# A change to a kernel

A Trainium2 kernel in Tile. Each change is traced through the code before it is run; then its result is given, and at the end why.

## The inputs

From the reference program:

~~~python
D_MODEL = 2048
BATCH = 1
SEQ = 256
DEPTH = 1
D_FF = 5632
FFN_RES_SCALE = 0.5
FOURIER_WIDTH = D_MODEL // 2
FOURIER_GROUPS = 4
FOURIER_GROUP_DIM = FOURIER_WIDTH // FOURIER_GROUPS
LRU_WIDTH = D_MODEL // 2
LRU_HEADS = 8
LRU_HEAD_DIM = LRU_WIDTH // LRU_HEADS
LRU_C = 8.0
N_DIRECTIONS = 2
CONV_WIDTH = 4
CONV_PAD_LEFT = 2
CONV_PAD_RIGHT = CONV_WIDTH - 1 - CONV_PAD_LEFT
N_BRANCHES = 2
IN_WIDTH = FOURIER_WIDTH + 2 * LRU_WIDTH + N_BRANCHES * D_MODEL
RMS_EPS = 1e-6
kernel_name = 'hybrid_fnet_rglru_macaron_encoder'
_drawn_inputs = setup_inputs
def setup_inputs(seed: int = 0) -> dict:
    key = jax.random.key(seed)
    ks = jax.random.split(key, 24)
    L, D, F = DEPTH, D_MODEL, D_FF
    H, Hd = LRU_HEADS, LRU_HEAD_DIM
    def nrm(k, shape, fan_in):
        return jax.random.normal(k, shape, jnp.float32) * (fan_in ** -0.5)
    def gain(k, shape):
        return 1.0 + 0.01 * jax.random.normal(k, shape, jnp.float32)
    def bias(k, shape):
        return 0.01 * jax.random.normal(k, shape, jnp.float32)
    a_c = jax.random.uniform(ks[14], (L, N_DIRECTIONS, H, Hd), jnp.float32, 0.9, 0.999)
    s_lam = a_c ** (1.0 / LRU_C)
    lru_lambda = jnp.log(s_lam) - jnp.log1p(-s_lam)
    return {
        'x': jax.random.normal(ks[0], (BATCH, SEQ, D), jnp.float32),
        'ffn1_norm': gain(ks[1], (L, D)),
        'ffn1_w_gate': nrm(ks[2], (L, D, F), D),
        'ffn1_w_up': nrm(ks[3], (L, D, F), D),
        'ffn1_w_down': nrm(ks[4], (L, F, D), F),
        'mix_norm': gain(ks[5], (L, D)),
        'w_in': nrm(ks[6], (L, D, IN_WIDTH), D),
        'b_gates': bias(ks[7], (L, N_BRANCHES, D)),
        'conv_w': nrm(ks[8], (L, CONV_WIDTH, LRU_WIDTH), CONV_WIDTH),
        'conv_b': bias(ks[9], (L, LRU_WIDTH)),
        'lru_wa': nrm(ks[10], (L, N_DIRECTIONS, H, Hd, Hd), Hd),
        'lru_ba': bias(ks[11], (L, N_DIRECTIONS, H, Hd)),
        'lru_wx': nrm(ks[12], (L, N_DIRECTIONS, H, Hd, Hd), Hd),
        'lru_bx': bias(ks[13], (L, N_DIRECTIONS, H, Hd)),
        'lru_lambda': lru_lambda,
        'proj_a': nrm(ks[15], (L, FOURIER_WIDTH, D), FOURIER_WIDTH),
        'proj_b': nrm(ks[16], (L, LRU_WIDTH, D), LRU_WIDTH),
        'w_out': nrm(ks[17], (L, D, D), D),
        'ffn2_norm': gain(ks[18], (L, D)),
        'ffn2_w_gate': nrm(ks[19], (L, D, F), D),
        'ffn2_w_up': nrm(ks[20], (L, D, F), D),
        'ffn2_w_down': nrm(ks[21], (L, F, D), F),
        'final_norm': gain(ks[22], (D,)),
    }
def setup_inputs(seed=0):
    import zlib
    import numpy as np
    out = dict(_drawn_inputs(seed))
    spreads = {}
    factors = {'ffn1_norm': 8.0,
     'mix_norm': 23.437,
     'b_gates': 46.238,
     'lru_ba': 64.0,
     'lru_bx': 53.038,
     'ffn2_norm': 63.893,
     'final_norm': 32.016,
     'conv_b': 8.0}
    for name, (base, spread) in spreads.items():
        noise = np.random.default_rng([zlib.crc32(name.encode()), seed]).standard_normal(out[name].shape)
        drawn = base * np.exp(spread * noise) if base else spread * noise
        out[name] = __import__('jax').numpy.asarray(drawn.astype(out[name].dtype))
    for name, factor in factors.items():
        out[name] = (out[name] * factor).astype(out[name].dtype)
    return out
~~~

## The kernel

This version passes the check below.

~~~python
from contextlib import ExitStack
import concourse.bass as bass
import concourse.tile as tile
from concourse import mybir
from concourse._compat import with_exitstack
F32 = mybir.dt.float32
F32R = mybir.dt.float32r
AF = mybir.ActivationFunctionType
ALU = mybir.AluOpType
P = 128
T = 256
D = 2048
F = 5632
KD = D // P
KF = F // P
NH = 8
EPS = 1e-6
CH = 16
PC = 8
C_G1, C_GM, C_G2, C_GF = 0, 16, 32, 48
C_BG = 64
C_CW = 96
C_CB = 128
C_BA = 136
C_BX = 152
C_LAM = 168
NPAR = 184
@with_exitstack
def encoder_kernel(ctx: ExitStack, tc, xT, par, tab, gu1, dn1, win, gates_w, proj, wout, gu2, dn2, outT):
    nc = tc.nc
    ACT, DVE = nc.scalar, nc.vector
    const = ctx.enter_context(tc.tile_pool(name="const", bufs=1))
    wraw = ctx.enter_context(tc.tile_pool(name="wraw", bufs=3))
    wspl = ctx.enter_context(tc.tile_pool(name="wspl", bufs=4))
    unit = ctx.enter_context(tc.tile_pool(name="unit", bufs=30))
    work = ctx.enter_context(tc.tile_pool(name="work", bufs=2))
    psum = ctx.enter_context(tc.tile_pool(name="psum", bufs=4, space=bass.MemoryType.PSUM))
    x = const.tile([P, KD, T], F32, name="x")
    pr = const.tile([P, NPAR], F32, name="pr")
    nc.scalar.dma_start(pr, par)
    ones = const.tile([P, P], F32, name="ones")
    DVE.memset(ones, 1.0)
    def unit_tile(dt, shape=(P, 2, 512), name="u"):
        return unit.tile(list(shape), dt, tag="u", name=name)
    def new_ps():
        return psum.tile([P, 2, 512], F32, tag="ps", name="ps")
    def col(c):
        return pr[:, c:c + 1]
    streams = [("gu1", gu1), ("dn1", dn1), ("win", win), ("gates", gates_w), ("proj", proj), ("wout", wout),
               ("gu2", gu2), ("dn2", dn2)]
    chunks, first_piece = [], {}
    for nm, ap in streams:
        first_piece[nm] = len(chunks) * (CH // PC)
        chunks += [ap[c] for c in range(ap.shape[0])]
    NPIECE = len(chunks) * (CH // PC)
    raws, pieces = {}, {}
    st = {"load": 0, "prep": 0}
    def load_upto(c):
        while st["load"] <= min(c, len(chunks) - 1):
            r = wraw.tile([P, CH * P], F32, tag="raw", name="raw")
            if st["load"] == 0:
                for h in range(CH // PC):
                    for j in range(2 * h, 2 * h + 2):
                        nc.scalar.dma_start(x[:, 4 * j:4 * j + 2, :], xT[:, 4 * j:4 * j + 2, :])
                        nc.scalar.dma_start(x[:, 4 * j + 2:4 * j + 4, :], xT[:, 4 * j + 2:4 * j + 4, :])
                    cs = slice(h * PC * P, (h + 1) * PC * P)
                    nc.sync.dma_start(r[:, cs], chunks[0][:, cs])
            else:
                nc.sync.dma_start(r, chunks[st["load"]])
            raws[st["load"]] = r
            st["load"] += 1
    def prep_upto(q):
        while st["prep"] <= min(q, NPIECE - 1):
            i = st["prep"]
            c, h = divmod(i, CH // PC)
            load_upto(c + 2)
            src = raws[c][:, h * PC * P:(h + 1) * PC * P]
            hi = wspl.tile([P, PC * P], F32R, tag="whi", name="whi")
            lo = wspl.tile([P, PC * P], F32R, tag="wlo", name="wlo")
            ACT.copy(hi, src)
            DVE.tensor_tensor(lo, src, hi.bitcast(F32), ALU.subtract)
            pieces[i] = (hi, lo)
            if h == CH // PC - 1:
                del raws[c]
            st["prep"] += 1
    LOOK = 2
    def run_stream(nm, ops, tile0=0):
        base = first_piece[nm] + tile0 // PC
        for q0 in range(0, len(ops), PC):
            q = base + q0 // PC
            prep_upto(q + LOOK)
            hi, lo = pieces.pop(q)
            group = ops[q0:q0 + PC]
            for t, (o, mv, first, last, done) in enumerate(group):
                nc.tensor.matmul(o[:, 0:512], lhsT=hi[:, t * P:(t + 1) * P], rhs=mv(0, 512), start=first, stop=False)
            for t, (o, mv, first, last, done) in enumerate(group):
                nc.tensor.matmul(o[:, 0:256], lhsT=lo[:, t * P:(t + 1) * P], rhs=mv(0, 256), start=False, stop=last)
            for (o, mv, first, last, done) in group:
                if done is not None:
                    done()
    class Pair:
        def __init__(self):
            self.ps = None
        def side(self, i):
            def get():
                if self.ps is None:
                    self.ps = new_ps()
                return self.ps[:, i, :]
            return get
    class Lazy:
        def __init__(self, get):
            self.get, self.v = get, None
        def __getitem__(self, k):
            if self.v is None:
                self.v = self.get()
            return self.v[k]
    def pair_ops(movs0, movs1, done, cut=None):
        pair = Pair()
        sides = [(Lazy(pair.side(0)), movs0), (Lazy(pair.side(1)), movs1)]
        n = len(movs0)
        cut = cut or n
        ops = []
        for k0, k1 in ((0, cut), (cut, n)):
            for i, (o, movs) in enumerate(sides):
                for k in range(k0, k1):
                    ops.append((o, movs[k], k == 0, k == n - 1,
                                (lambda: done(pair.ps)) if i == 1 and k == n - 1 else None))
        return ops
    def mov(tile_, i):
        return lambda a, b: tile_[:, i, a:b]
    def gather(ps, scale=None, name="t"):
        s = work.tile([P, 2, T], F32, tag="s", name="s")
        ACT.copy(s, ps[:, :, 256:512])
        t = work.tile([P, 2, T], F32, tag="t", name=name, bufs=3)
        DVE.tensor_tensor(t, ps[:, :, 0:256], s, ALU.add)
        return t
    def times_r(out, t, R):
        DVE.tensor_tensor(out, t, R.unsqueeze(1).to_broadcast([P, 2, T]), ALU.mult)
    def split_to(src, hi, lo):
        ACT.copy(hi, src)
        DVE.tensor_tensor(lo, src, hi.bitcast(F32), ALU.subtract)
    def gain_split(j, cg, mt):
        for i in range(2):
            k = 2 * j + i
            ACT.activation(mt[:, i, 0:256], x[:, k, :], AF.Copy, scale=col(cg + k))
            DVE.scalar_tensor_tensor(mt[:, i, 256:512], x[:, k, :], col(cg + k),
                                     mt[:, i, 0:256].bitcast(F32), ALU.mult, ALU.subtract)
    def sq_acc(j, acc):
        sq = acc if j == 0 else work.tile([P, 2, T], F32, tag="sq", name="sq", bufs=1)
        ACT.activation(sq, x[:, 2 * j:2 * j + 2, :], AF.Square)
        if j:
            DVE.tensor_tensor(acc, acc, sq, ALU.add)
    def rms_scale(acc):
        ps = new_ps()
        for i in range(2):
            nc.tensor.matmul(ps[:, 0, 0:256], lhsT=ones, rhs=acc[:, i, :], start=i == 0, stop=i == 1)
        ss = work.tile([P, 2, T], F32, tag="s", name="ss")
        ms, sd = ss[:, 0, :], ss[:, 1, :]
        DVE.tensor_scalar(ms, ps[:, 0, 0:256], 1.0 / D, EPS, ALU.mult, ALU.add)
        ACT.activation(sd, ms, AF.Sqrt)
        ye = work.tile([P, 2, T], F32, tag="t", name="ye", bufs=3)
        y, e = ye[:, 0, :], ye[:, 1, :]
        DVE.reciprocal(y, sd)
        DVE.tensor_tensor(e, ms, y, ALU.mult)
        DVE.tensor_tensor(e, e, y, ALU.mult)
        DVE.tensor_scalar(e, e, -0.5, 1.5, ALU.mult, ALU.add)
        R = work.tile([P, T], F32, tag="R", name="R")
        DVE.tensor_tensor(R, y, e, ALU.mult)
        return R
    def new_acc():
        return work.tile([P, 2, T], F32, tag="acc", name="acc")
    def ffn(gu_nm, dn_nm, m, R_get, after):
        G = []
        ops = []
        def gate_up(f):
            def done(ps):
                R = R_get()
                t = gather(ps)
                times_r(t, t, R)
                sl = work.tile([P, T], F32, tag="sl", name="sl")
                ACT.activation(sl, t[:, 0, :], AF.Silu)
                g = work.tile([P, T], F32, tag="g", name="g")
                DVE.tensor_tensor(g, sl, t[:, 1, :], ALU.mult)
                if f % 2 == 0:
                    G.append(unit_tile(F32R, name="G"))
                split_to(g, G[f // 2][:, f % 2, 0:256], G[f // 2][:, f % 2, 256:512])
            movs = [mov(m[k // 2], k % 2) for k in range(KD)]
            return pair_ops(movs, movs, done, KD // 2)
        for f in range(KF):
            ops += gate_up(f)
        run_stream(gu_nm, ops)
        ops = []
        for j in range(KD // 2):
            movs = [mov(G[k // 2], k % 2) for k in range(KF)]
            def done(ps, j=j):
                residual(ps, j, 0.5)
                after(j)
            ops += pair_ops(movs, movs, done)
        run_stream(dn_nm, ops)
    def residual(ps, j, scale):
        xs = x[:, 2 * j:2 * j + 2, :]
        s = work.tile([P, 2, T], F32, tag="s", name="s")
        ACT.activation(s, ps[:, :, 256:512], AF.Copy, scale=scale)
        DVE.tensor_tensor(s, s, xs, ALU.add)
        DVE.scalar_tensor_tensor(xs, ps[:, :, 0:256], scale, s, ALU.mult, ALU.add)
    class Norm:
        def __init__(self, cg):
            self.cg, self.m, self.R, self.acc = cg, [], None, None
        def moving(self, j):
            mt = unit_tile(F32R, name="m")
            gain_split(j, self.cg, mt)
            self.m.append(mt)
        def square(self, j):
            if j == 0:
                self.acc = new_acc()
            sq_acc(j, self.acc)
        def tile_ready(self, j):
            self.moving(j)
            self.square(j)
        def scale(self):
            if self.R is None:
                self.R = rms_scale(self.acc)
            return self.R
    sp8 = const.tile([P, 16], F32, name="sp8")
    nsp8 = const.tile([P, 16], F32, name="nsp8")
    def tables():
        t1h, t1l, tch, tsh = (unit_tile(F32R, name=n) for n in ("t1h", "t1l", "tch", "tsh"))
        tb = unit_tile(F32, name="tb")
        nc.scalar.dma_start(tb, tab)
        ACT.copy(t1h[:, :, 0:256], tb[:, :, 0:256])
        ACT.activation(t1h[:, :, 256:512], tb[:, :, 256:512], AF.Copy, scale=-1.0)
        DVE.tensor_tensor(t1l[:, :, 0:256], tb[:, :, 0:256], t1h[:, :, 0:256].bitcast(F32), ALU.subtract)
        DVE.scalar_tensor_tensor(t1l[:, :, 256:512], tb[:, :, 256:512], -1.0,
                                 t1h[:, :, 256:512].bitcast(F32), ALU.mult, ALU.subtract)
        for src, dst in ((tb[:, :, 0:256], tch), (tb[:, :, 256:512], tsh)):
            split_to(src, dst[:, :, 0:256], dst[:, :, 256:512])
        return t1h, t1l, tch, tsh
    def decay():
        lam = pr[:, C_LAM:C_LAM + 16]
        ab = work.tile([P, 16], F32, tag="sm1", name="ab", bufs=1)
        ACT.activation(ab, lam, AF.Abs)
        ex = work.tile([P, 16], F32, tag="sm2", name="ex", bufs=1)
        ACT.activation(ex, ab, AF.Exp, scale=-1.0)
        dn = work.tile([P, 16], F32, tag="sm3", name="dn", bufs=1)
        DVE.tensor_scalar(dn, ex, 2.0, None, ALU.add)
        DVE.reciprocal(dn, dn)
        z = work.tile([P, 16], F32, tag="sm4", name="z", bufs=1)
        DVE.tensor_tensor(z, ex, dn, ALU.mult)
        z2 = work.tile([P, 16], F32, tag="sm5", name="z2", bufs=1)
        DVE.tensor_tensor(z2, z, z, ALU.mult)
        acc = work.tile([P, 16], F32, tag="sm6", name="pacc", bufs=1)
        DVE.memset(acc, 2.0 / 19)
        for n in range(17, 0, -2):
            DVE.tensor_tensor(acc, acc, z2, ALU.mult)
            DVE.tensor_scalar(acc, acc, 2.0 / n, None, ALU.add)
        DVE.tensor_tensor(acc, acc, z, ALU.mult)
        mx = work.tile([P, 16], F32, tag="sm7", name="mx", bufs=1)
        DVE.tensor_scalar(mx, lam, -1.0, 0.0, ALU.mult, ALU.max)
        DVE.tensor_tensor(mx, mx, acc, ALU.add)
        DVE.tensor_scalar(sp8, mx, 8.0, None, ALU.mult)
        DVE.tensor_scalar(nsp8, mx, -8.0, None, ALU.mult)
    def mix(nm, after):
        m, R_get = nm.m, nm.scale
        movs = [mov(m[k // 2], k % 2) for k in range(KD)]
        zhl, v, vhl, gl, gates, yhl = [], [], [], [], [], []
        def win_pairs(n, done):
            ops = []
            for j in range(n):
                ops += pair_ops(movs, movs, lambda ps, j=j: done(j, ps), KD // 2)
            return ops
        def rec_done(j, ps):
            R = R_get()
            t = gather(ps)
            zp = work.tile([P, 2, 260], F32, tag="zp", name="zp", bufs=1)
            DVE.memset(zp[:, :, 0:2], 0.0)
            DVE.memset(zp[:, :, 258:260], 0.0)
            times_r(zp[:, :, 2:258], t, R)
            if j % 2 == 0:
                v.append(unit_tile(F32, (P, 4, T), name="v"))
            vt = v[j // 2]
            vh = unit_tile(F32R, name="vh")
            for i in range(2):
                h = 2 * j + i
                o = vt[:, 2 * (j % 2) + i, :]
                w = [col(C_CW + 4 * h + k) for k in range(4)]
                ACT.activation(o, zp[:, i, 0:256], AF.Identity, scale=w[0], bias=col(C_CB + h))
                for k in range(1, 4):
                    DVE.scalar_tensor_tensor(o, zp[:, i, k:k + 256], w[k], o, ALU.mult, ALU.add)
            vs = vt[:, 2 * (j % 2):2 * (j % 2) + 2, :]
            split_to(vs, vh[:, :, 0:256], vh[:, :, 256:512])
            vhl.append(vh)
        def four_done(j, ps):
            t = gather(ps)
            times_r(t, t, R_get())
            zt = unit_tile(F32R, name="zt")
            split_to(t, zt[:, :, 0:256], zt[:, :, 256:512])
            zhl.append(zt)
        def gelu_done(j, ps):
            t = gather(ps)
            times_r(t, t, R_get())
            if j % 2 == 0:
                gl.append(unit_tile(F32, (P, 4, T), name="gl"))
            ACT.activation(gl[j // 2][:, 2 * (j % 2):2 * (j % 2) + 2, :], t, AF.Gelu_apprx_tanh)
        def gate_done(d, ps):
            t = gather(ps)
            times_r(t, t, R_get())
            if d % 2 == 0:
                gates.append(unit_tile(F32, (P, 4, T), name="gt"))
            for b in range(2):
                ACT.activation(gates[d // 2][:, 2 * (d % 2) + b, :], t[:, b, :], AF.Sigmoid, bias=col(C_BG + 16 * b + d))
        ahl = []
        def dft_channels(g):
            zt = zhl[g]
            ps = new_ps()
            for b in range(2):
                seq = [(t1h, 0), (t1l, 0), (t1h, 1)]
                n = 0
                for k in range(2):
                    for tabl, lo in seq:
                        nc.tensor.matmul(ps[:, b, :], lhsT=zt[:, k, 256 * lo + b * P:256 * lo + (b + 1) * P],
                                         rhs=tabl[:, k, :], start=n == 0, stop=n == 5)
                        n += 1
            ah = unit_tile(F32R, name="ah")
            al = unit_tile(F32R, name="al")
            split_to(ps, ah, al)
            ahl.append((ah, al))
        def dft_tokens(g):
            ah, al = ahl[g]
            po = new_ps()
            for b in range(2):
                n = 0
                for k in range(2):
                    for half, tabl in ((0, tch), (1, tsh)):
                        c0 = 256 * half + b * P
                        nc.tensor.matmul(po[:, b, :], lhsT=ah[:, k, c0:c0 + P], rhs=tabl[:, k, :], start=n == 0, stop=False)
                        nc.tensor.matmul(po[:, b, 0:256], lhsT=al[:, k, c0:c0 + P], rhs=tabl[:, k, 0:256],
                                         start=False, stop=n == 3)
                        n += 1
            t = gather(po)
            yt = unit_tile(F32R, name="ya")
            split_to(t, yt[:, :, 0:256], yt[:, :, 256:512])
            yhl.append(yt)
        def gelu_dft_done(j, ps):
            gelu_done(j, ps)
            if j < 3:
                dft_channels(j + 1)
            dft_tokens(j)
        ri, us, yb = {}, {}, []
        def lru_gate_done(h, which, ps):
            t = gather(ps)
            if (which, h // 2) not in ri:
                ri[which, h // 2] = unit_tile(F32, (P, 2, 2, T), name="ri")
            o = ri[which, h // 2]
            for d in range(2):
                ACT.activation(o[:, h % 2, d, :], t[:, d, :], AF.Sigmoid, bias=col((C_BA, C_BX)[which] + 2 * h + d))
        def lru_tanh(c):
            for p in (2 * c, 2 * c + 1):
                u = us[p] = unit_tile(F32, (P, 2, 2, T), name="uu")
                for i in range(2):
                    h = 2 * p + i
                    for d in range(2):
                        ACT.activation(u[:, i, d, :], ri[0, p][:, i, d, :], AF.Tanh, scale=sp8[:, 2 * h + d:2 * h + d + 1])
        def lru_exp(c):
            for p in (2 * c, 2 * c + 1):
                r = ri[0, p]
                for i in range(2):
                    h = 2 * p + i
                    for d in range(2):
                        ACT.activation(r[:, i, d, :], r[:, i, d, :], AF.Exp, scale=nsp8[:, 2 * h + d:2 * h + d + 1])
        def lru_root(c):
            for p in (2 * c, 2 * c + 1):
                a, u, ig = (z.rearrange("p a b t -> p (a b t)") for z in (ri[0, p], us[p], ri[1, p]))
                q = unit_tile(F32, (P, 4 * T), name="q")
                DVE.tensor_tensor(q, a, a, ALU.mult)
                DVE.scalar_tensor_tensor(u, q, 1.0, u, ALU.add, ALU.mult)
                ACT.activation(u, u, AF.Sqrt)
                DVE.tensor_tensor(u, u, ig, ALU.mult)
        def lru_scan(p):
            a, u = ri[0, p], us[p]
            vv = v[p // 2][:, 2 * (p % 2):2 * (p % 2) + 2, :]
            DVE.tensor_tensor(u, u, vv.unsqueeze(2).to_broadcast([P, 2, 2, T]), ALU.mult)
            for i in range(2):
                DVE.tensor_tensor_scan(u[:, i, 0, :], a[:, i, 0, :], u[:, i, 0, :], 0.0, ALU.mult, ALU.add)
                DVE.tensor_tensor_scan(u[:, i, 1, ::-1], a[:, i, 1, ::-1], u[:, i, 1, ::-1], 0.0, ALU.mult, ALU.add)
            y = work.tile([P, 2, T], F32, tag="t", name="yr", bufs=3)
            DVE.tensor_tensor(y, u[:, :, 0, :], u[:, :, 1, :], ALU.add)
            DVE.tensor_tensor(y, y, gl[p // 2][:, 2 * (p % 2):2 * (p % 2) + 2, :], ALU.mult)
            yt = unit_tile(F32R, name="yb")
            split_to(y, yt[:, :, 0:256], yt[:, :, 256:512])
            yb.append(yt)
        after_gate = {4: [(lru_tanh, 0)], 5: [(lru_exp, 0)], 6: [(lru_root, 0)], 7: [(lru_scan, 0)], 8: [(lru_scan, 1)],
                      9: [(lru_tanh, 1)], 10: [(lru_exp, 1)], 11: [(lru_root, 1)], 12: [(lru_scan, 2)], 13: [(lru_scan, 3)]}
        def gate_lru_done(d, ps):
            gate_done(d, ps)
            for f, arg in after_gate.get(d, ()):
                f(arg)
        run_stream("win", win_pairs(4, four_done) + win_pairs(4, rec_done), 0)
        t1h, t1l, tch, tsh = tables()
        dft_channels(0)
        run_stream("win", win_pairs(4, gelu_dft_done), 256)
        ops = []
        for d in range(KD):
            ops += pair_ops(movs, movs, lambda ps, d=d: gate_lru_done(d, ps), KD // 2)
            if d < NH:
                mv = [mov(vhl[d // 2], d % 2)]
                for which in range(2):
                    ops += pair_ops(mv, mv, lambda ps, h=d, which=which: lru_gate_done(h, which, ps))
        run_stream("gates", ops)
        mg = []
        ops = []
        for d in range(KD):
            def done(ps, d=d):
                t = gather(ps)
                DVE.tensor_tensor(t, t, gates[d // 2][:, 2 * (d % 2):2 * (d % 2) + 2, :], ALU.mult)
                g = work.tile([P, T], F32, tag="g", name="mgd")
                DVE.tensor_tensor(g, t[:, 0, :], t[:, 1, :], ALU.add)
                if d % 2 == 0:
                    mg.append(unit_tile(F32R, name="mg"))
                split_to(g, mg[d // 2][:, d % 2, 0:256], mg[d // 2][:, d % 2, 256:512])
            ops += pair_ops([mov(yhl[k // 2], k % 2) for k in range(8)], [mov(yb[k // 2], k % 2) for k in range(8)], done)
        run_stream("proj", ops)
        ops = []
        for j in range(KD // 2):
            def done(ps, j=j):
                residual(ps, j, 1.0)
                after(j)
            mvs = [mov(mg[k // 2], k % 2) for k in range(KD)]
            ops += pair_ops(mvs, mvs, done, KD // 2)
        run_stream("wout", ops)
    n1 = Norm(C_G1)
    load_upto(2)
    for j in range(KD // 2):
        n1.moving(j)
        if j % 4 == 0:
            prep_upto(j // 4)
    for j in range(KD // 2):
        n1.square(j)
    decay()
    nm = Norm(C_GM)
    ffn("gu1", "dn1", n1.m, n1.scale, nm.tile_ready)
    n2 = Norm(C_G2)
    mix(nm, n2.tile_ready)
    acc = new_acc()
    ffn("gu2", "dn2", n2.m, n2.scale, lambda j: sq_acc(j, acc))
    R = rms_scale(acc)
    for j in range(KD // 2):
        o = work.tile([P, 2, T], F32, tag="t", name="o", bufs=3)
        for i in range(2):
            k = 2 * j + i
            DVE.scalar_tensor_tensor(o[:, i, :], x[:, k, :], col(C_GF + k), R, ALU.mult, ALU.mult)
        nc.sync.dma_start(outT[:, 2 * j:2 * j + 2, :], o)
def kernel(**inputs):
    import numpy as np
    import concourse.bacc as bacc
    from concourse.bass_utils import run_bass_kernel_spmd
    a = {k: np.asarray(v) for k, v in inputs.items()}
    def tiles(w):
        k, n = w.shape
        return w.reshape(k // P, P, n // P, P).transpose(2, 0, 1, 3)
    def chunked(t):
        t = t.reshape(-1, P, P)
        return np.ascontiguousarray(t.reshape(-1, CH, P, P).transpose(0, 2, 1, 3).reshape(-1, P, CH * P))
    def per_part(v):
        return v.reshape(-1, P).T
    def pairs(t):
        t = t.reshape(-1, 2, 2, KD // 2, P, P)
        return t.transpose(0, 2, 1, 3, 4, 5).reshape(-1, P, P)
    def gate_up(n):
        return chunked(pairs(np.stack([tiles(a[n + "_w_gate"][0]), tiles(a[n + "_w_up"][0])], axis=1)))
    w = a["w_in"][0]
    four, rec, gelu, gts = (tiles(z) for z in np.split(w, [1024, 2048, 3072], axis=1))
    win = chunked(np.concatenate([pairs(four), pairs(rec), pairs(gelu)], axis=0))
    gts = pairs(np.stack([gts[:16], gts[16:]], axis=1)).reshape(16, 32, P, P)
    wa = a["lru_wa"][0].transpose(1, 0, 2, 3)
    wx = a["lru_wx"][0].transpose(1, 0, 2, 3)
    lru = np.concatenate([wa, wx], axis=1)
    gates = chunked(np.concatenate([np.concatenate([gts[:NH], lru], axis=1).reshape(-1, P, P),
                                    gts[NH:].reshape(-1, P, P)], axis=0))
    proj = chunked(np.stack([tiles(a["proj_a"][0]), tiles(a["proj_b"][0])], axis=1))
    cw = a["conv_w"][0].reshape(4, NH, P).transpose(2, 1, 0).reshape(P, 32)
    def heads(v):
        return v[0].reshape(2, NH, P).transpose(2, 1, 0).reshape(P, 16)
    par = np.concatenate([
        per_part(a["ffn1_norm"][0]), per_part(a["mix_norm"][0]), per_part(a["ffn2_norm"][0]), per_part(a["final_norm"]),
        per_part(a["b_gates"][0]), cw, per_part(a["conv_b"][0]),
        heads(a["lru_ba"]), heads(a["lru_bx"]), heads(a["lru_lambda"]),
    ], axis=1)
    n = np.arange(256)
    ang = 2.0 * np.pi * ((n[:, None] * n[None, :]) % 256) / 256.0
    tab = np.concatenate([np.cos(ang), np.sin(ang)], axis=1) / 16.0
    tab = tab.astype(np.float32).reshape(2, P, 512).transpose(1, 0, 2)
    xT = a["x"][0].T.reshape(KD, P, T).transpose(1, 0, 2)
    arrays = {
        "xT": xT, "par": par, "tab": tab,
        "gu1": gate_up("ffn1"), "dn1": chunked(tiles(a["ffn1_w_down"][0])),
        "win": win, "gates_w": gates, "proj": proj, "wout": chunked(pairs(tiles(a["w_out"][0]))),
        "gu2": gate_up("ffn2"), "dn2": chunked(tiles(a["ffn2_w_down"][0])),
    }
    arrays = {k: np.ascontiguousarray(v) for k, v in arrays.items()}
    nc = bacc.Bacc("TRN2", target_bir_lowering=False, num_devices=1, dynamic_dma_scratch_size=1024)
    args = [nc.dram_tensor(k, v.shape, mybir.dt.from_np(v.dtype), kind="ExternalInput").ap() for k, v in arrays.items()]
    out = nc.dram_tensor("outT", (P, KD, T), F32, kind="ExternalOutput").ap()
    with tile.TileContext(nc) as tc:
        encoder_kernel(tc, *args, out)
    r = run_bass_kernel_spmd(nc, [arrays], core_ids=[0])
    got = r.results[0]["outT"]
    return np.ascontiguousarray(got.transpose(2, 1, 0).reshape(1, T, D))
~~~

## The check

Each version is built for the chip and then run in the instruction-level simulator with its race detector on. The run must end, and the outputs must be finite and agree with the reference within bounds. A version can fail by a data race, a semaphore race, a deadlock, NaN or inf, wrong values, a read of memory that it has not written, or a refusal by the build. The simulator fills memory that was never written with NaN and refuses most reads of bytes that still belong to an earlier tile. Tile gives a tile its slot at its first write; tiles of one tag take their slots in the order in which the code first writes them, while other ready work may be reordered; a deadlock over slots is found when the kernel is built.

## Change 1, to the kernel above

~~~diff
--- before.py
+++ after.py
@@ -17,6 +17,8 @@
 EPS = 1e-6
 CH = 16
 PC = 8
+GROUPS1 = [(4, 4)] + [(1, 8)] * 40
+GROUPS2 = [(1, 8)] * 44
 C_G1, C_GM, C_G2, C_GF = 0, 16, 32, 48
 C_BG = 64
 C_CW = 96
@@ -37,9 +39,11 @@
     psum = ctx.enter_context(tc.tile_pool(name="psum", bufs=4, space=bass.MemoryType.PSUM))
     x = const.tile([P, KD, T], F32, name="x")
     pr = const.tile([P, NPAR], F32, name="pr")
-    nc.scalar.dma_start(pr, par)
     ones = const.tile([P, P], F32, name="ones")
     DVE.memset(ones, 1.0)
+    sp8 = const.tile([P, 16], F32, name="sp8")
+    nsp8 = const.tile([P, 16], F32, name="nsp8")
+    ACT.copy(sp8, ones[:, 0:16])
     def unit_tile(dt, shape=(P, 2, 512), name="u"):
         return unit.tile(list(shape), dt, tag="u", name=name)
     def new_ps():
@@ -59,12 +63,16 @@
         while st["load"] <= min(c, len(chunks) - 1):
             r = wraw.tile([P, CH * P], F32, tag="raw", name="raw")
             if st["load"] == 0:
-                for h in range(CH // PC):
-                    for j in range(2 * h, 2 * h + 2):
-                        nc.scalar.dma_start(x[:, 4 * j:4 * j + 2, :], xT[:, 4 * j:4 * j + 2, :])
-                        nc.scalar.dma_start(x[:, 4 * j + 2:4 * j + 4, :], xT[:, 4 * j + 2:4 * j + 4, :])
-                    cs = slice(h * PC * P, (h + 1) * PC * P)
-                    nc.sync.dma_start(r[:, cs], chunks[0][:, cs])
+                nc.sync.dma_start(x[:, 0:2, :], xT[:, 0:2, :])
+                nc.sync.dma_start(pr, par)
+                nc.sync.dma_start(r[:, 0:4 * P], chunks[0][:, 0:4 * P])
+                nc.sync.dma_start(x[:, 2:4, :], xT[:, 2:4, :])
+                nc.sync.dma_start(r[:, 4 * P:8 * P], chunks[0][:, 4 * P:8 * P])
+                nc.sync.dma_start(r[:, 8 * P:16 * P], chunks[0][:, 8 * P:16 * P])
+            elif st["load"] <= 3:
+                c = st["load"]
+                nc.sync.dma_start(r, chunks[c])
+                nc.sync.dma_start(x[:, 4 * c:4 * c + 4, :], xT[:, 4 * c:4 * c + 4, :])
             else:
                 nc.sync.dma_start(r, chunks[st["load"]])
             raws[st["load"]] = r
@@ -77,8 +85,9 @@
             src = raws[c][:, h * PC * P:(h + 1) * PC * P]
             hi = wspl.tile([P, PC * P], F32R, tag="whi", name="whi")
             lo = wspl.tile([P, PC * P], F32R, tag="wlo", name="wlo")
-            ACT.copy(hi, src)
-            DVE.tensor_tensor(lo, src, hi.bitcast(F32), ALU.subtract)
+            for a, b in ((0, 4 * P), (4 * P, 8 * P)) if i == 0 else ((0, 8 * P),):
+                ACT.copy(hi[:, a:b], src[:, a:b])
+                DVE.tensor_tensor(lo[:, a:b], src[:, a:b], hi[:, a:b].bitcast(F32), ALU.subtract)
             pieces[i] = (hi, lo)
             if h == CH // PC - 1:
                 del raws[c]
@@ -91,13 +100,18 @@
             prep_upto(q + LOOK)
             hi, lo = pieces.pop(q)
             group = ops[q0:q0 + PC]
-            for t, (o, mv, first, last, done) in enumerate(group):
-                nc.tensor.matmul(o[:, 0:512], lhsT=hi[:, t * P:(t + 1) * P], rhs=mv(0, 512), start=first, stop=False)
-            for t, (o, mv, first, last, done) in enumerate(group):
+            for t, (o, mv, first, last, done, wide) in enumerate(group):
+                w = hi[:, t * P:(t + 1) * P]
+                if wide:
+                    nc.tensor.matmul(o[:, 0:512], lhsT=w, rhs=mv(0, 512), start=first, stop=False)
+                else:
+                    nc.tensor.matmul(o[:, 0:256], lhsT=w, rhs=mv(0, 256), start=first, stop=False)
+                    nc.tensor.matmul(o[:, 0:256], lhsT=w, rhs=mv(256, 512), start=False, stop=False)
+            for t, (o, mv, first, last, done, wide) in enumerate(group):
                 nc.tensor.matmul(o[:, 0:256], lhsT=lo[:, t * P:(t + 1) * P], rhs=mv(0, 256), start=False, stop=last)
-            for (o, mv, first, last, done) in group:
-                if done is not None:
-                    done()
+            for op in group:
+                if op[4] is not None:
+                    op[4]()
     class Pair:
         def __init__(self):
             self.ps = None
@@ -114,17 +128,20 @@
             if self.v is None:
                 self.v = self.get()
             return self.v[k]
-    def pair_ops(movs0, movs1, done, cut=None):
-        pair = Pair()
-        sides = [(Lazy(pair.side(0)), movs0), (Lazy(pair.side(1)), movs1)]
-        n = len(movs0)
+    def pair_ops(jobs, cut=None, wide=True):
+        n = len(jobs[0][0])
         cut = cut or n
+        sides = []
+        for m0, m1, done in jobs:
+            pair = Pair()
+            for i, movs in enumerate((m0, m1)):
+                last = (lambda done=done, pair=pair: done(pair.ps)) if i else None
+                sides.append((Lazy(pair.side(i)), movs, last))
         ops = []
-        for k0, k1 in ((0, cut), (cut, n)):
-            for i, (o, movs) in enumerate(sides):
-                for k in range(k0, k1):
-                    ops.append((o, movs[k], k == 0, k == n - 1,
-                                (lambda: done(pair.ps)) if i == 1 and k == n - 1 else None))
+        for k0 in range(0, n, cut):
+            for o, movs, done in sides:
+                for k in range(k0, k0 + cut):
+                    ops.append((o, movs[k], k == 0, k == n - 1, done if k == n - 1 else None, wide))
         return ops
     def mov(tile_, i):
         return lambda a, b: tile_[:, i, a:b]
@@ -169,7 +186,7 @@
         return R
     def new_acc():
         return work.tile([P, 2, T], F32, tag="acc", name="acc")
-    def ffn(gu_nm, dn_nm, m, R_get, after):
+    def ffn(gu_nm, dn_nm, m, R_get, after, groups):
         G = []
         ops = []
         def gate_up(f):
@@ -185,9 +202,11 @@
                     G.append(unit_tile(F32R, name="G"))
                 split_to(g, G[f // 2][:, f % 2, 0:256], G[f // 2][:, f % 2, 256:512])
             movs = [mov(m[k // 2], k % 2) for k in range(KD)]
-            return pair_ops(movs, movs, done, KD // 2)
-        for f in range(KF):
-            ops += gate_up(f)
+            return movs, movs, done
+        f = 0
+        for n, cut in groups:
+            ops += pair_ops([gate_up(f + i) for i in range(n)], cut)
+            f += n
         run_stream(gu_nm, ops)
         ops = []
         for j in range(KD // 2):
@@ -195,7 +214,7 @@
             def done(ps, j=j):
                 residual(ps, j, 0.5)
                 after(j)
-            ops += pair_ops(movs, movs, done)
+            ops += pair_ops([(movs, movs, done)])
         run_stream(dn_nm, ops)
     def residual(ps, j, scale):
         xs = x[:, 2 * j:2 * j + 2, :]
@@ -221,8 +240,6 @@
             if self.R is None:
                 self.R = rms_scale(self.acc)
             return self.R
-    sp8 = const.tile([P, 16], F32, name="sp8")
-    nsp8 = const.tile([P, 16], F32, name="nsp8")
     def tables():
         t1h, t1l, tch, tsh = (unit_tile(F32R, name=n) for n in ("t1h", "t1l", "tch", "tsh"))
         tb = unit_tile(F32, name="tb")
@@ -266,7 +283,7 @@
         def win_pairs(n, done):
             ops = []
             for j in range(n):
-                ops += pair_ops(movs, movs, lambda ps, j=j: done(j, ps), KD // 2)
+                ops += pair_ops([(movs, movs, lambda ps, j=j: done(j, ps))], KD // 2)
             return ops
         def rec_done(j, ps):
             R = R_get()
@@ -347,12 +364,11 @@
             dft_tokens(j)
         ri, us, yb = {}, {}, []
         def lru_gate_done(h, which, ps):
-            t = gather(ps)
             if (which, h // 2) not in ri:
                 ri[which, h // 2] = unit_tile(F32, (P, 2, 2, T), name="ri")
             o = ri[which, h // 2]
             for d in range(2):
-                ACT.activation(o[:, h % 2, d, :], t[:, d, :], AF.Sigmoid, bias=col((C_BA, C_BX)[which] + 2 * h + d))
+                ACT.activation(o[:, h % 2, d, :], ps[:, d, 0:256], AF.Sigmoid, bias=col((C_BA, C_BX)[which] + 2 * h + d))
         def lru_tanh(c):
             for p in (2 * c, 2 * c + 1):
                 u = us[p] = unit_tile(F32, (P, 2, 2, T), name="uu")
@@ -394,17 +410,18 @@
             gate_done(d, ps)
             for f, arg in after_gate.get(d, ()):
                 f(arg)
-        run_stream("win", win_pairs(4, four_done) + win_pairs(4, rec_done), 0)
+        run_stream("win", win_pairs(4, four_done), 0)
         t1h, t1l, tch, tsh = tables()
+        run_stream("win", win_pairs(4, rec_done), 128)
         dft_channels(0)
         run_stream("win", win_pairs(4, gelu_dft_done), 256)
         ops = []
         for d in range(KD):
-            ops += pair_ops(movs, movs, lambda ps, d=d: gate_lru_done(d, ps), KD // 2)
+            ops += pair_ops([(movs, movs, lambda ps, d=d: gate_lru_done(d, ps))], KD // 2)
             if d < NH:
                 mv = [mov(vhl[d // 2], d % 2)]
                 for which in range(2):
-                    ops += pair_ops(mv, mv, lambda ps, h=d, which=which: lru_gate_done(h, which, ps))
+                    ops += pair_ops([(mv, mv, lambda ps, h=d, which=which: lru_gate_done(h, which, ps))], wide=False)
         run_stream("gates", ops)
         mg = []
         ops = []
@@ -417,7 +434,7 @@
                 if d % 2 == 0:
                     mg.append(unit_tile(F32R, name="mg"))
                 split_to(g, mg[d // 2][:, d % 2, 0:256], mg[d // 2][:, d % 2, 256:512])
-            ops += pair_ops([mov(yhl[k // 2], k % 2) for k in range(8)], [mov(yb[k // 2], k % 2) for k in range(8)], done)
+            ops += pair_ops([([mov(yhl[k // 2], k % 2) for k in range(8)], [mov(yb[k // 2], k % 2) for k in range(8)], done)])
         run_stream("proj", ops)
         ops = []
         for j in range(KD // 2):
@@ -425,23 +442,23 @@
                 residual(ps, j, 1.0)
                 after(j)
             mvs = [mov(mg[k // 2], k % 2) for k in range(KD)]
-            ops += pair_ops(mvs, mvs, done, KD // 2)
+            ops += pair_ops([(mvs, mvs, done)], KD // 2)
         run_stream("wout", ops)
     n1 = Norm(C_G1)
     load_upto(2)
     for j in range(KD // 2):
         n1.moving(j)
-        if j % 4 == 0:
-            prep_upto(j // 4)
+        if j < 2:
+            prep_upto(j)
     for j in range(KD // 2):
         n1.square(j)
     decay()
     nm = Norm(C_GM)
-    ffn("gu1", "dn1", n1.m, n1.scale, nm.tile_ready)
+    ffn("gu1", "dn1", n1.m, n1.scale, nm.tile_ready, GROUPS1)
     n2 = Norm(C_G2)
     mix(nm, n2.tile_ready)
     acc = new_acc()
-    ffn("gu2", "dn2", n2.m, n2.scale, lambda j: sq_acc(j, acc))
+    ffn("gu2", "dn2", n2.m, n2.scale, lambda j: sq_acc(j, acc), GROUPS2)
     R = rms_scale(acc)
     for j in range(KD // 2):
         o = work.tile([P, 2, T], F32, tag="t", name="o", bufs=3)
@@ -462,11 +479,16 @@
         return np.ascontiguousarray(t.reshape(-1, CH, P, P).transpose(0, 2, 1, 3).reshape(-1, P, CH * P))
     def per_part(v):
         return v.reshape(-1, P).T
-    def pairs(t):
-        t = t.reshape(-1, 2, 2, KD // 2, P, P)
-        return t.transpose(0, 2, 1, 3, 4, 5).reshape(-1, P, P)
-    def gate_up(n):
-        return chunked(pairs(np.stack([tiles(a[n + "_w_gate"][0]), tiles(a[n + "_w_up"][0])], axis=1)))
+    def pairs(t, groups=None):
+        t = t.reshape(-1, 2, KD, P, P)
+        out, f = [], 0
+        for n, cut in groups or [(1, KD // 2)] * len(t):
+            g = t[f:f + n].reshape(2 * n, KD // cut, cut, P, P)
+            out.append(g.transpose(1, 0, 2, 3, 4).reshape(-1, P, P))
+            f += n
+        return np.concatenate(out)
+    def gate_up(n, groups):
+        return chunked(pairs(np.stack([tiles(a[n + "_w_gate"][0]), tiles(a[n + "_w_up"][0])], axis=1), groups))
     w = a["w_in"][0]
     four, rec, gelu, gts = (tiles(z) for z in np.split(w, [1024, 2048, 3072], axis=1))
     win = chunked(np.concatenate([pairs(four), pairs(rec), pairs(gelu)], axis=0))
@@ -492,9 +514,9 @@
     xT = a["x"][0].T.reshape(KD, P, T).transpose(1, 0, 2)
     arrays = {
         "xT": xT, "par": par, "tab": tab,
-        "gu1": gate_up("ffn1"), "dn1": chunked(tiles(a["ffn1_w_down"][0])),
+        "gu1": gate_up("ffn1", GROUPS1), "dn1": chunked(tiles(a["ffn1_w_down"][0])),
         "win": win, "gates_w": gates, "proj": proj, "wout": chunked(pairs(tiles(a["w_out"][0]))),
-        "gu2": gate_up("ffn2"), "dn2": chunked(tiles(a["ffn2_w_down"][0])),
+        "gu2": gate_up("ffn2", GROUPS2), "dn2": chunked(tiles(a["ffn2_w_down"][0])),
     }
     arrays = {k: np.ascontiguousarray(v) for k, v in arrays.items()}
     nc = bacc.Bacc("TRN2", target_bir_lowering=False, num_devices=1, dynamic_dma_scratch_size=1024)
~~~

### Trace

1. The hunks in order.
   - Constants: `GROUPS1` is one (4, 4) plus forty (1, 8). `GROUPS2` is forty-four (1, 8).
   - Prologue: the `pr` load moves. `sp8` and `nsp8` are created early, and `ACT.copy(sp8, ones[:, 0:16])` is added.
   - `load_upto`: `x` is loaded in parts beside raw chunks 0 to 3 on the sync queue, with `c = st["load"]` in the new branch.
   - `prep_upto`: piece 0 is split in two halves of `whi` and `wlo`.
   - `run_stream`: a `wide` field is added; narrow ops issue two 256-column matmuls into one range.
   - `pair_ops`: takes jobs, each with a `Pair` from tag `ps`.
   - `ffn`: takes groups. `Norm` is otherwise unchanged.
   - `mix`: the win stream is split, with `tables()` between. The LRU gates read PSUM directly.
   - Main: `if j < 2: prep_upto(j)`.
   - Host: `pairs` and `gate_up` take groups.

2. Prologue. `ones` is memset before the ACT copy of 16 columns, and both sides are [128, 16]. `decay()` later writes all of `sp8` with `DVE.tensor_scalar(sp8, mx, 8.0, None, ALU.mult)`, before `lru_tanh` reads it. Tile orders the two writes. `pr` is traced in load 0, before `gain_split` calls `col(cg + k)`. This closes.

3. Does `c = st["load"]` disturb the loop? `c` is the parameter in `while st["load"] <= min(c, len(chunks) - 1)`.
   - `load_upto(2)`: load 0 goes by the first branch and the counter becomes 1. Load 1 sets c = 1 and the counter becomes 2. The test 2 <= 1 fails, so the call ends after chunks 0 and 1.
   - `n1.moving(0)` reads x rows 0 and 1, written by load 0.
   - `prep_upto(0)`: i = 0, c = 0, `load_upto(2)` loads chunk 2 and x rows 8 to 11.
   - `prep_upto(1)`: `divmod(1, 2)` gives c = 0, and `load_upto(2)` has nothing left to load.
   
   No raw chunk is missing for its piece here.

4. Who writes x rows 12 to 15 before `n1.moving(6)`? Only load 3 does, through `x[:, 4 * c:4 * c + 4, :]` with c = 3. Load 3 needs `load_upto(3)`, which first comes from piece 2 (`divmod(2, 2)` gives c = 1). Piece 2 is prepared by `run_stream`'s `prep_upto(q + LOOK)` with q = 0, after all the moving and square loops. So `ACT.activation(mt[:, i, 0:256], x[:, k, :], ...)` with k = 12 to 15 is traced before any write of those bytes. `sq_acc(6)` and `sq_acc(7)` read them too. Tile then holds the DMA behind these reads as a write after read. That is a certain read of unwritten SBUF, met when the simulator runs.

5. Piece 0 halves: columns 0 to 511 and 512 to 1023 cover all of 1024. `r[:, 0:4 * P]` and `r[:, 4 * P:8 * P]` supply them, and `r[:, 8 * P:16 * P]` supplies piece 1. This closes.

6. The (4, 4) group. `pair_ops` has four jobs, so eight sides; n = 16, cut = 4. Each k block holds 8 × 4 = 32 ops, 128 in all. The first block writes:
   - ops 0 to 7: job 0, ps tile A, banks for side 0 and side 1;
   - ops 8 to 15: job 1, tile B;
   - ops 16 to 23: job 2, tile C;
   - ops 24 to 31: job 3, tile D.
   
   Each `[P, 2, 512]` F32 tile is 4096 bytes per partition, two banks. `bufs=4` gives 16 KiB, all of PSUM as the Trainium skill's PSUM page sizes it. A to D occupy every slot from op 31 on. The sums in separate banks do not clear each other's bits.

7. When does A free? In the last block, ops 96 to 103 finish job 0, and op 103 calls `done(pair.ps)`. Its body is unchanged: `R = R_get()` and then `t = gather(ps)`. `n1.R` is None, since nothing in main calls `n1.scale` earlier, so `rms_scale(self.acc)` runs first. It does `ps = new_ps()`, a fifth tile E, first written by the `ones` matmul. At that point A still awaits its readers, and B, C and D still await their last block and their gathers.

8. Could A's gather go ahead of E by reordering? A is released after `ACT.copy(s, ps[:, :, 256:512])` and the add that reads both `ps` and `s`. That `s` is a tile of tag `s`. In code order `rms_scale` writes its own tag `s` tile, `ss`, first: `DVE.tensor_scalar(ms, ps[:, 0, 0:256], ...)`. Tiles of one tag get their first writes in code order, so the gather's `s` must follow `ss`, even though tag `s` has a second slot. `ss` reads E. The chain is:
   - E's first write waits for A's slot;
   - A's slot waits for the gather's copy into `s`;
   - `s` waits for the first write of `ss`;
   - `ss` waits for E's matmul.
   
   Tag `t` repeats it, with `ye` before `t`.

9. Could B, C or D free a slot instead? Their `done` calls come at ops 111, 119 and 127. Each also gathers into `s` and `t` tiles later in the same tag order, behind `ss`. Tag `ps` order also puts E next. No slot can come free, so the cycle is closed regardless of timing. With the former one-job groups, only one or two ps tiles were live when the first `done` ran, so E had a free slot. That explains why the same callback order worked before.

10. Host layout: for (4, 4), `reshape(2 * n, KD // cut, cut, P, P)` is (8, 4, 4, ...), and the transpose puts the k block outside the sides. That equals the op order. The total is 128 + 40 × 32 = 1408 tiles, 88 chunks. For cut = 8 it reproduces the old layout. This closes.

11. Narrow LRU gates: n = 1. The matmuls are hi by moving hi with start, hi by moving lo, and lo by moving hi with stop, all on `o[:, 0:256]`. The sum equals the old gathered sum, and ACT reads only the written `ps[:, d, 0:256]`. ACT may read PSUM. This closes.

12. The win split: four uses 4 × 32 = 128 ops, so rec starts at tile 128, piece 16, and gelu at tile 256. Pieces are popped in order. `tables()` runs before `dft_channels(0)`, as before. The unit tag still holds the same tiles when `dft_channels(0)` is called. This closes.

13. Weighing. Two certain faults stand. The x rows 12 to 15 read shows only when the program executes. The slot cycle in steps 7 to 9 stops the scheduling of the kernel, which precedes any simulation. The slot deadlock is therefore expected first, with the unwritten read as the runner-up should the build report it or get past the cycle.

Verdict before the run: it deadlocks (chance of passing: 2 in 100).

### Result

The version deadlocked.

~~~text
DeadlockException: Deadlock detected!
Tile zp_7007 (needed by I-7008, InstMemset from kernel.py::292) is waiting for a slot of tag 'zp' (without tag= or offset=, a tile's tag is its name) of pool 'work' (bufs=1); all of that tag's slots are held by zp_6902.
Tile ps_482 (needed by I-483, InstMatmult from kernel.py::173) is waiting for a slot of tag 'ps' (without tag= or offset=, a tile's tag is its name) of pool 'psum' (bufs=4); all of that tag's slots are held by ps_210, ps_231, ps_254, ps_275.
Tile whi_648 (needed by I-650, InstTensorCopy from kernel.py::89) is waiting for a slot of tag 'whi' (without tag= or offset=, a tile's tag is its name) of pool 'wspl' (bufs=4); all of that tag's slots are held by whi_540, whi_572, whi_605, whi_626.
Tile raw_700 (needed by I-701, InstDMACopy from kernel.py::77) is waiting for a slot of tag 'raw' (without tag= or offset=, a tile's tag is its name) of pool 'wraw' (bufs=3); all of that tag's slots are held by raw_538, raw_603, raw_646.
If the tiles on a line above must be live at the same time, raise bufs= for their tag or give some of them another tag.
  line 525, in kernel: with tile.TileContext(nc) as tc:
~~~

## Trying a fix

Steps 6 to 9 found it: ps_482 is tile E, and ps_210, ps_231, ps_254 and ps_275 are A to D. E needs a fourth slot free, so the group must hold three pairs. Step 4's late load of x rows 12 to 15 is mended too.

~~~diff
--- before.py
+++ after.py
@@ -18,5 +18,5 @@
 CH = 16
 PC = 8
-GROUPS1 = [(4, 4)] + [(1, 8)] * 40
+GROUPS1 = [(3, 4)] + [(1, 8)] * 41
 GROUPS2 = [(1, 8)] * 44
 C_G1, C_GM, C_G2, C_GF = 0, 16, 32, 48
@@ -449,5 +449,5 @@
     for j in range(KD // 2):
         n1.moving(j)
-        if j < 2:
+        if j < 3:
             prep_upto(j)
     for j in range(KD // 2):
~~~

Three pairs leave `rms_scale` the fourth slot, and host and kernel share `GROUPS1`: 3 + 41 = 44 pairs, 96 + 1312 = 1408 tiles. `prep_upto(2)` at j = 2 traces load 3 before `moving(6)`. Its raw slot needs only pieces 0 and 1, already traced, and three of four `whi` slots are used. The remaining risk is a later fault that the build error hid, in the win split or the narrow gates; both counts close. Chance of passing: 88 in 100.

The patched version passed the check.

The run confirms that `(3, 4)` and `j < 3` together pass the check; the patched version was not run on a chip. It cures the slot cycle, and gives up one pair of the interleaved group. "the group must hold three pairs" is too strong: two also leave a slot, as does taking the norm sum before the fourth pair's first write. `j < 3` was not tested alone.

## Why change 1 failed

The deciding rule is stated with the check: tiles of one tag are first written in code order and take their slot then; `bufs=4` is from the code. Before the change, `pair_ops` served one job with one `Pair`, so a slot stayed free for the norm sum.

For x rows 12 to 15 the rule is that every byte needs a write traced before its read. Load 0 used to bring in all of `x`; no run showed this fault.

On a chip. The build stops while the instructions are being ordered, so no program exists and nothing reaches a chip.

The trace in hindsight. Steps 6 to 9 decided it, and the message confirms the four holders and the waiting matmul.

Step 4's fault is real by the code, but the build stopped before any run could show it. In the patched version `prep_upto(2)` reaches `load_upto(3)` before `n1.moving(6)`; no run had the late load without the slot cycle.

The result settles step 13's doubt over which fault stops the version first. No step rested on left-out lines.

To carry over. When a change interleaves more accumulation groups, count the PSUM slots live at the first completion callback and add any tile that callback requests before it evacuates its own. When a load is split over several steps, also check that the step which brings in each part is traced before that part's first read. Here rows 12 to 15 came late because they were tied to chunk 3, which only `load_upto(3)` brings in; the reassigned `c` was not the cause, since `load_upto(2)` stops before chunk 3 either way.
